# A change to a kernel

A Trainium2 kernel in raw Bass. Each change is traced through the code before it is run; then its result is given, and at the end why.

## The inputs

From the reference program:

~~~python
D_MODEL = 1024
BATCH = 1
SEQ = 256
DEPTH = 1
N_META = 16
NORM_EPS = 1e-6
DA_HEADS = 8
DA_HEAD_DIM = 64
DA_V_DIM = 2 * DA_HEAD_DIM
DA_QK = DA_HEADS * 2 * DA_HEAD_DIM
DA_V = DA_HEADS * DA_V_DIM
Q_BLOCK = 128
ALIBI_SLOPES = tuple(2.0 ** (-8.0 * (h + 1) / DA_HEADS) for h in range(DA_HEADS))
DN_HEADS = 8
DN_HEAD_DIM = 128
DN_QK = DN_HEADS * DN_HEAD_DIM
DN_V = DN_HEADS * DN_HEAD_DIM
DN_CONV = 4
DN_CHUNK = 64
N_GROUPS = 4
EXPERTS_PER_GROUP = 8
N_EXPERTS = N_GROUPS * EXPERTS_PER_GROUP
D_EXPERT = 256
TOP_K = 2
IN_SIZES = (DA_QK, DA_QK, DA_V, DN_QK, DN_QK, DN_V, DN_V, DN_HEADS, DN_HEADS, D_MODEL, D_MODEL)
IN_OFFSETS = tuple(int(s) for s in np.cumsum(IN_SIZES)[:-1])
W_IN_COLS = int(sum(IN_SIZES))
kernel_name = "hybrid_diffattn_gdn_hmoe_block"
F32 = jnp.float32
~~~

The reference program's inputs, by name, type and shape:

~~~text
x: float32 [1, 256, 1024]
meta_tokens: float32 [16, 1024]
norm1_w: float32 [1, 1024]
w_in: float32 [1, 1024, 9232]
lambda_q1: float32 [1, 64]
lambda_k1: float32 [1, 64]
lambda_q2: float32 [1, 64]
lambda_k2: float32 [1, 64]
da_subln_w: float32 [1, 128]
dn_conv_w: float32 [1, 4, 3072]
dn_A_log: float32 [1, 8]
dn_dt_bias: float32 [1, 8]
dn_norm_w: float32 [1, 128]
w_branch_attn: float32 [1, 1024, 1024]
w_branch_dn: float32 [1, 1024, 1024]
w_out: float32 [1, 1024, 1024]
norm2_w: float32 [1, 1024]
router_group_w: float32 [1, 1024, 4]
router_group_b: float32 [1, 4]
router_expert_w: float32 [1, 1024, 32]
router_expert_b: float32 [1, 32]
expert_w_gate: float32 [1, 32, 1024, 256]
expert_w_up: float32 [1, 32, 1024, 256]
expert_w_down: float32 [1, 32, 256, 1024]
final_norm_w: float32 [1024]
~~~

## The kernel

This version passes the check below. Parts that the changes do not touch are left out, as marked.

~~~python
from contextlib import ExitStack
import math
import concourse.bass as bass
from concourse import mybir
P = 128
D = 1024
NC = D // P
Q = P // 2
META = 16
SEQ = 256
L = META + SEQ
TT = SEQ // P
H = 8
# ... lines 14 to 22 left out
UNIT = 2048
# ... lines 24 to 32 left out
W_COL = dict(aq=0, ak=1024, av=2048, dq=3072, dk=4096, dv=5120, gate=6144, ga=7184, gb=8208)
BA_COL = 7168
KINDS = ["ak", "av", "aq", "dq", "dk", "dv", "gate", "ga", "ya", "gb", "yd", "out"]
TILES = [(kind, j) for kind in KINDS for j in range(8)]
FIRST = {kind: 8 * i for i, kind in enumerate(KINDS)}
SPLIT = [n for n, (kind, _) in enumerate(TILES) if kind != "out"]
AHEAD = 2
NSPLIT = AHEAD + 2
TSLOTS = 6
# ... lines 42 to 46 left out
def hybrid_block(nc, x, meta_tokens, norm1_w, w_in, lambda_q1, lambda_k1, lambda_q2, lambda_k2, da_subln_w,
# ... lines 48 to 50 left out
    with ExitStack() as ctx:
        def sem(name):
            return ctx.enter_context(nc.semaphore(name))
# ... lines 54 to 75 left out
        w_hi = [rounded(f"w_hi{i}", TSLOTS * UNIT + i * D, NC, P) for i in range(NSPLIT)]
# ... lines 77 to 119 left out
        dqT, dkT = new(H, L), new(H, L)
        dv_start = top[0]
        dv_tok, dvT_meta, dkT_meta = new(TT, H, P), new(H, META), new(H, META)
# ... lines 123 to 129 left out
        NPREP = 3
        dist, bias = new(TT, L), new(NPREP, L)
# ... lines 132 to 152 left out
        yd_hi, yd_lo = rounded("yd_hi", zone, H, SEQ), rounded("yd_lo", zone + 2048, H, SEQ)
        gateT = rounded("gateT", top[0], H, SEQ, F32)
        new(H * SEQ)
        mix_lo = rounded("mix_lo", top[0], NC, SEQ)
        gaT = new(H, SEQ)
        gbT = at(yaT_start, H, SEQ)
        mixT = gaT
        um = at(zone + 8 * 512, H, P)
        h_tok = at(uT_start, TT, D)
        u2_start = uT_start + 2 * UNIT + UNIT + 288
        u2T = at(u2_start, NC, SEQ)
        u2, u2T_all = at(u2_start, TT, D), at(dqk_start, NC, SEQ)
        top[0] = zone + UNIT
        r_w = at(uT_start + TT * D, NC, 36)
        down_twin = [at(u2_start + TT * D, UNIT), at(uT_start, UNIT), at(zone + 2 * UNIT, UNIT), at(zone + UNIT, UNIT)]
        r_b, norm2_pc = at(u2_start + TT * D + UNIT, 36), at(u2_start + TT * D + UNIT + 36, NC)
        ssq_part = new(TT, 4)
        lg, me, me2, e1, e2 = new(TT, 36), new(TT, 32), new(TT, 32), new(TT, 32), new(TT, 32)
        cum, asg = new(TT, 32), new(TT, 32)
        gsel, gd, pen, pen_cum = new(TT, 4), new(TT, 4), new(TT, 4), new(TT, 4)
        assert top[0] <= zone + 2 * UNIT
        top[0] = uT_start + TT * D
        eq, comb, rank, ovf = (new(TT, 32) for _ in range(4))
        sc, ovcnt = new(12, TT), new(2)
        ovi = new(1).bitcast(I32)
        assert top[0] <= uT_start + TT * D + NC * 36
        mix_hi = rounded("mix_hi", zone + 2 * UNIT, NC, SEQ)
        top[0] = zone + 3 * UNIT
        hid, hidT = new(D_EXPERT), new(2, P)
        xg, pickT = at(shapes, NC, P), at(u2_start + TT * D + UNIT + 36 + NC, TT, P)
        assert shapes + D <= shapes_end and u2_start + TT * D + UNIT + 36 + NC + TT * P <= yaT_start
        ftmp, fhT = at(4 * UNIT, SEQ), at(5 * UNIT, 2, SEQ)
        dsb = at(shapes, D)
        junk = dsb
        fnorm_b = at(3 * UNIT, D)
        last_gate_twin = new(UNIT)
        after_experts = -(-top[0] // 8) * 8
        gate_up_twin = [at(yaT_start, UNIT), at(yaT_start + UNIT, UNIT), at(after_experts, UNIT), at(after_experts + UNIT, UNIT),
                        at(u2_start - 2 * UNIT, UNIT), at(u2_start - UNIT, UNIT), last_gate_twin]
        result, osq2 = at(yaT_start, TT, D), at(u2_start - 2 * UNIT, TT, D)
        assert u2_start - 2 * UNIT >= uT_start + TT * D + NC * 36 and u2_start + TT * D + UNIT + 36 + NC <= yaT_start
        assert zone == yaT_start + UNIT and after_experts >= zone + 4096 and after_experts + 2 * UNIT <= FLOATS
        vec_in, wba_in, small_in = sem("vec_in"), sem("wba_in"), sem("small_in")
        x_in = [sem("x_in0"), sem("x_in1"), sem("x_in_meta")]
        h_in, norms_in, stored = sem("h_in"), sem("norms_in"), sem("stored")
        slot_in = [sem(f"slot_in{i}") for i in range(SLOTS)]
        twin_in = {i: sem(f"twin_in{i}") for i in TWINS}
        ident_ready, const_ready = sem("ident_ready"), sem("const_ready")
        vec_T, vec_ready = sem("vec_T"), sem("vec_ready")
        rs_halved, k_meta, k_own = sem("rs_halved"), sem("k_meta"), sem("k_own")
        ssq_ready, var_ready, rstd_ready, xn_ready = sem("ssq_ready"), sem("var_ready"), sem("rstd_ready"), sem("xn_ready")
        xT_ready, uT_ready = sem("xT_ready"), sem("uT_ready")
        ba_ready, ba_meta_ready, ba_spread, ba_logits = sem("ba_ready"), sem("ba_meta_ready"), sem("ba_spread"), sem("ba_logits")
        g_exp, g_ready, gc_ready, gc_copied, gate_cols = sem("g_exp"), sem("g_ready"), sem("gc_ready"), sem("gc_copied"), sem("gate_cols")
        cols_dve, lam_dot, lam_exp = sem("cols_dve"), sem("lam_dot"), sem("lam_exp")
        tile_ready, tile_copied, mixed = sem("tile_ready"), sem("tile_copied"), sem("mixed")
        tr_ready, tr_copied = sem("tr_ready"), sem("tr_copied")
        bias_ready, scores_ready, biased, exp_ready, w_ready = (sem("bias_ready"), sem("scores_ready"), sem("biased"), sem("exp_ready"), sem("w_ready"))
        o_ready, osq_ready, oss_ready = sem("o_ready"), sem("osq_ready"), sem("oss_ready")
        conv_ready, csig, silu_ready, csq_ready, css_ready, rs_ready, qk_ready, spread_ready, o_copied = (sem("conv_ready"), sem("csig"), sem("silu_ready"), sem("csq_ready"), sem("css_ready"), sem("rs_ready"), sem("qk_ready"), sem("spread_ready"), sem("o_copied"))
        gate_ready = sem("gate_ready")
        w_hi_ready, w_lo_ready, u_hi, u_lo = sem("w_hi_ready"), sem("w_lo_ready"), sem("u_hi"), sem("u_lo")
        yd_hi_ready, yd_lo_ready = sem("yd_hi_ready"), sem("yd_lo_ready")
        ya_hi_ready, ya_lo_ready, mix_hi_ready, mix_lo_ready = sem("ya_hi_ready"), sem("ya_lo_ready"), sem("mix_hi_ready"), sem("mix_lo_ready")
        out_hi_ready, out_lo_ready = sem("out_hi_ready"), sem("out_lo_ready")
        dn_pe = [sem("dn_pe_a"), sem("dn_pe_b")]
        dn_dve = [sem("dn_dve_a"), sem("dn_dve_b")]
        dn_act = [sem("dn_act_a"), sem("dn_act_b")]
        dn_pool = [sem("dn_pool_a"), sem("dn_pool_b")]
        dve_step, act_step, pool_step = sem("dve_step"), sem("act_step"), sem("pool_step")
        ssq2_ready, var2_ready, rstd2_ready, u2_ready, hT_ps, hT_ready = (
            sem(n) for n in ("ssq2_ready", "var2_ready", "rstd2_ready", "u2_ready", "hT_ps", "hT_ready"))
        f_u2T_ps, f_u2T = sem("f_u2T_ps"), sem("f_u2T")
        logits_ready, r_exp_in, r_exp, assigned, ranked, routed = (sem("logits_ready"), sem("r_exp_in"), sem("r_exp"), sem("assigned"), sem("ranked"), sem("routed"))
        rank_ready, comb_ready, ovf_ready, ov_sum, ov_flag = sem("rank_ready"), sem("comb_ready"), sem("ovf_ready"), sem("ov_sum"), sem("ov_flag")
        picked, gathered, xg_a, xg_d, g_sig, hid_ready, hidT_ps, hidT_ready, down_a, down_d, combined = (
            sem(n) for n in ("picked", "gathered", "xg_a", "xg_d", "g_sig", "hid_ready", "hidT_ps", "hidT_ready",
                             "down_a", "down_d", "combined"))
        gate_used, up_used, down_used, pick_made, hid_step, f_step = sem("gate_used"), sem("up_used"), sem("down_used"), sem("pick_made"), sem("hid_step"), sem("f_step")
        f_in, f_h, f_sig, f_hT, f_y, f_acc, f_sum = (sem(n) for n in ("f_in", "f_h", "f_sig", "f_hT", "f_y", "f_acc", "f_sum"))
# ... lines 233 to 238 stand in the diff
        w_gate_e = expert_w_gate[0].rearrange("e (p c) f -> p e (c f)", c=NC)
        w_up_e = expert_w_up[0].rearrange("e (p c) f -> p e (c f)", c=NC)
        w_down_r = expert_w_down[0].rearrange("e (p c) n -> p e (c n)", c=2)
        w_down_c = expert_w_down[0].rearrange("e (p c) n -> p e c n", c=2)
        w_down_e = expert_w_down[0].rearrange("e (c p) n -> p e c n", p=P)
# ... lines 244 to 252 stand in the diff
            return unit(u)[:, :, half * P:(half + 1) * P]
        def low_of(n):
            u, half = divmod(n, 2)
            return ring_lo[u % TSLOTS][:, :, half * P:(half + 1) * P]
        def split_high(q):
            src = split_source(nc.scalar, q)
            if q >= NSPLIT:
# ... lines 260 to 268 stand in the diff
            q = SPLIT.index(n)
            return [q + AHEAD] if q + AHEAD < len(SPLIT) else []
        def row(v, n):
            return v.rearrange("a n -> (a n)").unsqueeze(0).broadcast_to([P, n])
        def gate_up_in(s, odd):
            return gate_up_twin[s] if odd and s in TWINS else ring[:, s, :]
        def gate_up(s, odd):
            return gate_up_in(s, odd).rearrange("p (c f) -> p c f", c=NC)
        def down_in(e, odd):
            return down_twin[e] if odd and NC + e in TWINS else ring[:, NC + e, :]
        def down_of(e, odd):
            return down_in(e, odd).rearrange("p (c n) -> p c n", c=2)
        ARRIVAL = (2, 0, 1)
        TOKENS = [slice(META + t * P, META + (t + 1) * P) for t in range(TT)] + [slice(0, META)]
        BY_DVE = ("ya", "yd", "out")
        def wait_tile_out(eng, n):
            kind = TILES[n][0]
            same = [i for i in range(n + 1) if (TILES[i][0] in BY_DVE) == (kind in BY_DVE)]
            eng.wait_ge(mixed if kind in BY_DVE else tile_copied, len(same))
        ATT_UNITS = H * TT
        SLOTS_A = 24 + 2
        UNIT_SLOT = [i - 7 for i in range(7)] + [2 * i for i in range(ATT_UNITS - 7)]
        FIRST_SLOT = UNIT_SLOT[0]
        def unit_at(m):
            return UNIT_SLOT.index(m) if m in UNIT_SLOT else None
        def head_at(m):
            i = unit_at(m)
            return i // TT if i is not None and i % TT == TT - 1 else None
        def tap(k, c):
            return vec[:, V_CONV + k * 3 * H + c:V_CONV + k * 3 * H + c + 1]
        def spread_bank(h):
            return bank[5 + h % 2]
        def merge_rows(a, width):
            return a.unsqueeze(2).broadcast_to([P, a.shape[1], width])
        TR = []
        for h in range(H):
            TR.append(("v", h))
        for m in range(FIRST_SLOT, SLOTS_A):
            if unit_at(m - 2) is not None:
                TR.append(("w", unit_at(m - 2)))
            if m >= 16 + 2 and m - 2 < 24:
                TR.append(("dv", m - 2 - 16))
        TR_NO = {k: i for i, k in enumerate(TR)}
        STEPS = ["s0", "s1", "s2", "s3", "s4", "s5", "s6", "s7", "t1", "x2", "t2", "x3", "t3", "v", "o", "q"]
        META_STEPS = ["s0", "s1", "s2", "s3", "s4", "s5", "s6", "s7", "w", "m"]
        GROUPS = [[("meta", 0, s)] for s in META_STEPS]
        for s in STEPS[:-1]:
            GROUPS.append([(0, 0, s), (0, 1, s)])
        GROUPS += [[(1, 0, "s0"), (1, 1, "s0")], [(0, 0, "q"), (0, 1, "q")]]
        for s in STEPS[1:]:
            GROUPS.append([(1, 0, s), (1, 1, s)])
        DN = [k for group in GROUPS for k in group]
        SIGNALS = {
            "dve": {"s0": ("masked", "a0"), "s1": ("a",), "s2": ("a16",), "s3": ("a2", "p"), "s4": ("a4",), "s5": ("a8",), "s6": ("t16",),
                    "s7": ("kd", "bv"), "t1": ("t32",), "x2": ("r",), "t2": ("t64",), "x3": ("x3",), "t3": ("t128",), "w": ("um",),
                    "m": ("m",), "o": ("state", "sumsq"), "q": ("normed",)},
            "act": {"s0": ("decay", "grow"), "s2": ("at",), "s3": ("a2",), "s4": ("a4",), "s5": ("a8",), "s7": ("x1", "tt"),
                    "x2": ("x2",), "v": ("v",), "m": ("m",), "o": ("sq", "kept"), "q": ("root",)},
            "pool": {"s2": ("q_scaled",), "s5": ("off",), "q": ("gated",)},
        }
        NOT_META, NOT_CHUNK, NOT_LAST = ("p", "grow", "x1", "q_scaled", "off"), ("bv",), ("kd", "state")
        def signals(engine, t, step):
            if engine == "pe":
                return [step]
            skip = NOT_META if t == "meta" else NOT_CHUNK + (NOT_LAST if t == TT - 1 else ())
            return [name for name in SIGNALS[engine].get(step, ()) if name not in skip]
        def count_of(engine, t, c, name):
            made = [(chunk, name_) for chunk, chain, step in DN if chain == c for name_ in signals(engine, chunk, step)]
            return made.index((t, name)) + 1
        def wait_dn(eng, engine, t, c, name):
            eng.wait_ge({"pe": dn_pe, "dve": dn_dve, "act": dn_act, "pool": dn_pool}[engine][c], count_of(engine, t, c, name))
        def small(c, i, half):
            return work[c][i].rearrange("p h (a e) -> p a (h e)", a=1)[:, 0, half * 4 * Q:(half + 1) * 4 * Q].rearrange("p (h e) -> p h e", e=Q)
        def diagonal(a, q):
            return a[q * Q:(q + 1) * Q, :, q * Q:(q + 1) * Q]
        every, first_half, rest = slice(None), slice(0, H // 2), slice(H // 2, H)
        RESULTS = [[(every, every, slice(0, SEQ - P)), (every, first_half, slice(SEQ - P, SEQ))],
                   [(every, rest, slice(SEQ - P, SEQ))]]
        AFTER = 4
        filler = list(range(FIRST["dq"] + SLOTS_A, FIRST["yd"] - AFTER))
        after = list(range(FIRST["yd"] - AFTER, FIRST["yd"]))
# ... lines 350 to 385 left out
        def _(sp):
            sp.dma_start(xin[0:META, 2, :], meta_tokens).then_inc(x_in[2], 16)
            def load_unit(first_expert, odd, s):
                signal = (twin_in if odd and s in TWINS else slot_in)[s]
                if s < NC:
                    e, m = divmod(s, 2)
                    src, dst = (w_gate_e, w_up_e)[m], gate_up_in(s, odd)
                else:
                    e = s - NC
                    src, dst = w_down_r, down_in(e, odd)
                sp.dma_start(dst, src[:, bass.ds(first_expert + e, 1), :].rearrange("p a x -> p (a x)")).then_inc(signal, 16)
            for t in range(TT):
                sp.dma_start(xin[:, t, :], x[0, t * P:(t + 1) * P, :]).then_inc(x_in[t], 16)
            for u in range(N_UNITS):
# ... lines 400 to 402 left out
                src = branch_v[kind] if kind in branch_v else w_in_v
                c0 = (0 if kind in branch_v else W_COL[kind]) + j * P
                sp.dma_start(unit(u), src[:, :, c0:c0 + 2 * P]).then_inc(slot_in[u % TSLOTS], 16)
# ... lines 406 to 411 left out
                if u == FIRST["gate"] // 2 + 4:
# ... lines 413 to 465 left out
            def load_last(first_expert):
# ... lines 467 to 470 left out
                for half in range(2):
                    cols = slice(half * 512, (half + 1) * 512)
# ... lines 473 to 491 left out
                if t:
                    sp.wait_ge(out_a, 1)
                sp.dma_start(out[0, t * P:(t + 1) * P, :], result[:, t, :]).then_inc(stored, 16)
            sp.wait_ge(stored, 16 * TT)
        @block.gpsimd
        def _(pool):
            n_step = [0]
            def link(ins):
                n_step[0] += 1
                ins.then_inc(pool_step, 1)
                pool.wait_ge(pool_step, n_step[0])
            def select(o, i, pattern, op, fill, base, mult):
                return pool.affine_select(out=o, in_=i, pattern=pattern, compare_op=op, fill=fill,
                                          base=base, channel_multiplier=mult)
            link(pool.memset(ones, 1.0))
            select(ident, ones, [[-1, P]], ALU.is_equal, 0.0, 0, 1).then_inc(ident_ready, 1)
            pool.memset(c_eps, EPS)
            pool.memset(one_of, 0.0)
            for keep in (keep4, keep32):
                link(pool.memset(keep, 1.0))
                pool.memset(keep[:, :, 0:1], 0.0)
            pool.memset(c_one, 1.0)
            link(pool.memset(causal_add, 0.0))
            select(tri, ones, [[1, P]], ALU.is_ge, 0.0, 0, -1)
            select(strict, ones, [[1, P]], ALU.is_gt, 0.0, 0, -1)
            link(select(causal_add, causal_add, [[1, P]], ALU.is_ge, NEG, 0, -1))
            def blocks(dst, src, size, fill=0.0):
                v = dst.rearrange("p (b s) -> p b s", s=size)
                w = src.rearrange("p (b s) -> p b s", s=size)
                link(select(v, w, [[-size, P // size], [0, size]], ALU.is_ge, fill, 0, 1))
                link(select(v, v, [[size, P // size], [0, size]], ALU.is_ge, fill, size - 1, -1))
            blocks(block16, ones, META)
            blocks(tri16, tri, META)
            blocks(causal_add16, causal_add, META, NEG)
            for q in range(2):
                rows, cols = slice(q * Q, (q + 1) * Q), slice(q * Q, (q + 1) * Q)
                pool.tensor_copy(ident_c[rows, :], ident[rows, cols])
                link(pool.tensor_copy(block16_c[rows, :], block16[rows, cols]))
                link(pool.memset(off32_c[rows, :], 0.0))
                for b in range(2):
                    half = slice(q * Q + 32 * b, q * Q + 32 * b + 32)
                    link(pool.memset(off32_c[half, 32 * b:32 * b + 32], 1.0))
                link(pool.tensor_scalar(off64_c[rows, :], off32_c[rows, :], -1.0, 1.0, ALU.mult, ALU.add))
                link(pool.tensor_tensor(off32_c[rows, :], off32_c[rows, :], block16_c[rows, :], ALU.subtract))
            link(pool.tensor_copy(own_head, block16.rearrange("p (b s) -> p b s", s=META)[:, :, 0]))
            pool.tensor_copy(spread16[0:META, :].rearrange("p (b s) -> p b s", s=META),
                             ident[0:META, 0:META].unsqueeze(1).broadcast_to([META, H, META]))
            pool.wait_ge(xn_ready, 3)
            pool.iota(slot_no.bitcast(I32), [[1, CAP]], base=0, channel_multiplier=0)
            for t in range(TT):
                pool.iota(dist[:, t, :].bitcast(I32), [[1, L]], base=-(META + t * P), channel_multiplier=-1)
            pool.memset(v_meta, 0.0)
            for i in range(2):
                pool.memset(wT[:, i, 0, :], 0.0)
            for i in range(2):
                pool.memset(cbuf[:, i, 0:CONV - 1], 0.0)
            for i in range(2):
                pool.memset(one_of[:, 16 * i:16 * i + 1], 1.0)
            pool.memset(c_rs, 0.5 * math.log(P) + math.log(1.0 - LAMBDA_INIT))
            pool.memset(c_mean_eps, EPS * P)
            pool.memset(c_q, EPS * P * 1e-6)
            group = ident.rearrange("p (g r) -> p g r", r=32)
            pool.tensor_tensor(pair_f[:, 0:4], group[:, :, 0], group[:, :, 16], ALU.add)
            link(pool.tensor_tensor(low_rows, ident[:, 16:17], ident[:, 48:49], ALU.add))
            link(pool.tensor_tensor(low_rows, low_rows, ident[:, 80:81], ALU.add))
            link(pool.tensor_tensor(low_rows, low_rows, ident[:, 112:113], ALU.add))
            link(pool.tensor_scalar(low_rows, low_rows, -1.0, None, ALU.mult))
            link(pool.memset(rsum, 0.0))
            pool.tensor_copy(slot_no, slot_no.bitcast(I32))
            link(pool.tensor_copy(dist, dist.bitcast(I32)))
            for t in range(TT):
                last = select(dist[:, t, :], dist[:, t, :], [[-1, L]], ALU.is_ge, NEG, META + t * P, 1)
            last.then_inc(const_ready, 1)
            def att_prep(i):
                h, t = divmod(i, TT)
                b = i % NPREP
                if i == 0:
                    pool.wait_ge(const_ready, 1)
                if i >= NPREP:
                    pool.wait_ge(biased, i - NPREP + 1)
# ... lines 572 to 581 stand in the diff
                if t == "meta":
                    return
                if s == "s2":
                    wait_dn(pool, "pe", t, c, "s2")
                    wait_dn(pool, "act", t, c, "grow")
                    q = dqT[:, hs, META + t * P:META + (t + 1) * P]
                    pool.tensor_tensor(q, q, w[7], ALU.mult).then_inc(dn_pool[c], 1)
                elif s == "s5":
                    wait_dn(pool, "pe", t, c, "s5")
                    wait_dn(pool, "act", t, c, "at")
                    pool.tensor_tensor(small(c, 4, 0), small(c, 6, 1), off32_c.unsqueeze(1).broadcast_to([P, 4, Q]), ALU.mult)
                    pool.tensor_tensor(small(c, 4, 1), small(c, 6, 1), off64_c.unsqueeze(1).broadcast_to([P, 4, Q]),
                                       ALU.mult).then_inc(dn_pool[c], 1)
                elif s == "q":
                    wait_dn(pool, "dve", t, c, "normed")
                    y = gateT[:, hs, t * P:(t + 1) * P]
                    pool.tensor_tensor(y, y, w[5], ALU.mult).then_inc(dn_pool[c], 1)
            for what, arg in BEHIND:
                if what == "dn":
                    dn(*arg)
            pool.wait_ge(yd_lo_ready, 2)
            pool.wait_ge(tile_ready, FIRST["gb"] + 8)
            pool.dma_start(norm2_pc, norm2_w[0].rearrange("(p c) -> p c", c=NC)).then_inc(norms_in, 16)
            pool.dma_start(r_w[:, :, 0:4], router_group_w[0].rearrange("(c p) n -> p c n", p=P)).then_inc(norms_in, 16)
            pool.dma_start(r_w[:, :, 4:36], router_expert_w[0].rearrange("(c p) n -> p c n", p=P)).then_inc(norms_in, 16)
            pool.dma_start(r_b[:, 0:4], row(router_group_b, 4)).then_inc(norms_in, 16)
            pool.dma_start(r_b[:, 4:36], row(router_expert_b, 32)).then_inc(norms_in, 16)
            pool.wait_ge(rank_ready, 1)
            pool.tensor_scalar(eq, rank, float(CAP), None, ALU.is_ge).then_inc(routed, 1)
            pool.wait_ge(routed, 1)
            pool.wait_ge(comb_ready, 1)
            pool.tensor_tensor(ovf, eq, comb, ALU.mult).then_inc(ovf_ready, 1)
        @block.tensor
        def _(pe):
            pe.wait_ge(ident_ready, 1)
            def keep_clock(ps, times, src=ident):
                for _ in range(times):
                    pe.matmul(ps[:, 0:P], ident, src, start=True, stop=True)
            keep_clock(bank[1], 10)
            for i, t in enumerate(ARRIVAL):
                rows = P if t < TT else META
                pe.wait_ge(xn_ready, i + 1)
                for c in range(NC):
                    last = pe.transpose(bank[2 + 2 * t + c // 4][:, (c % 4) * P:(c % 4) * P + rows],
                                        xin[0:rows, t, c * P:(c + 1) * P], ident[0:rows, 0:rows])
                last.then_inc(xT_ready, 1)
                if t == 0:
                    pe.wait_ge(vec_in, 16 * 5)
                    pe.transpose(bank[0][:, 0:N_VEC], vec_rows[0:N_VEC, :], ident[0:N_VEC, 0:N_VEC]).then_inc(vec_T, 1)
                keep_clock(bank[1], (2, 13, 5)[t])
            def ba_logit_products():
                pe.wait_ge(wba_in, 16)
                for t in range(3):
                    rows, c0 = (P, META + t * P) if t < TT else (META, 0)
                    for c in range(NC):
                        last = pe.matmul(bank[2][0:rows, 16 * t:16 * t + 16], uT[:, c, c0:c0 + rows], w_ba[:, c, :],
                                         start=(c == 0), stop=(c == NC - 1))
                last.then_inc(ba_ready, 1)
            def tile(n, chunks=range(NC)):
                kind, j = TILES[n]
                u, half = divmod(n, 2)
                if n in SPLIT:
                    q = SPLIT.index(n)
                    hi, lo = w_hi[q % NSPLIT], low_of(n)
                if chunks[0] == 0:
                    if n in SPLIT:
                        wait_split(pe, q)
                    else:
                        pe.wait_ge(slot_in[u % TSLOTS], 16 * (u // TSLOTS + 1))
                    if n >= 2:
                        wait_tile_out(pe, n - 2)
                ps = bank[n % 2]
                if kind == "out":
                    t, i = j % 2, j // 2
                    pe.wait_ge(out_lo_ready, i + 1)
                    for c in chunks:
                        if j == 0:
                            pe.wait_ge(mix_lo_ready, c + 1)
                        for k, (a, b) in enumerate(((mix_hi, out_hi), (mix_hi, out_lo), (mix_lo, out_hi))):
                            last = pe.matmul(ps[:, 0:SEQ], a[:, c, t * P:(t + 1) * P], b[i][:, c, :],
                                             start=(c == 0 and k == 0), stop=(c == NC - 1 and k == 2))
                else:
# ... lines 664 to 671 left out
                    else:
                        s_hi, s_lo = (uT_hi, uT_lo) if kind in ("ak", "av", "dq", "dk", "dv") else (uT_hi[:, :, META:], uT_lo[:, :, META:])
                    for c in chunks:
                        for i, (a, b) in enumerate(((hi, s_hi), (hi, s_lo), (lo, s_hi))):
# ... lines 676 to 683 left out
            def tr_values(h, key, src, with_meta):
                tr_free(key)
                if with_meta:
                    pe.transpose(bank[4][0:META, 0:P], src[:, 0:META], ident)
                for t in range(TT):
                    last = pe.transpose(bank[4][:, (t + 1) * P:(t + 2) * P], src[:, META + t * P:META + (t + 1) * P], ident)
                last.then_inc(tr_ready, 1)
            def first_tile():
                pe.wait_ge(w_hi_ready, 1)
                pe.wait_ge(u_hi, 3)
                for i, (a, b) in enumerate(((w_hi[0], uT_hi), (low_of(0), uT_hi), (w_hi[0], uT_lo))):
                    if i:
                        pe.wait_ge(w_lo_ready if i == 1 else u_lo, 1 if i == 1 else 3)
# ... lines 697 to 718 left out
            def decay_sums():
                pe.wait_ge(g_ready, 1)
                real, own = slice(0, 2 * H), slice(2 * H, NCOL)
# ... lines 722 to 725 left out
            def att_scores(i):
# ... lines 727 to 731 left out
                for m in range(2):
                    half = slice(64 * m, 64 * m + 64)
# ... lines 734 to 788 left out
            for m in range(FIRST_SLOT, SLOTS_A):
                tile(FIRST["dq"] + m)
                if m == FIRST_SLOT:
                    decay_sums()
                if unit_at(m) is not None:
                    att_scores(unit_at(m))
                key_sums(m)
                if unit_at(m - 2) is not None:
                    att_turn(unit_at(m - 2))
                if m >= 18 and m - 2 < 24:
                    h = m - 18
                    pe.wait_ge(silu_ready, m - 2 + 1)
                    tr_values(h, ("dv", h), acc[:, (m - 2) % NACC, :], False)
                if unit_at(m - 3) is not None:
                    att_out(unit_at(m - 3))
                if head_at(m - 4) in (3, 7):
                    att_ss(head_at(m - 4) // 4)
            def dn(t, c, s):
# ... lines 807 to 810 left out
                if (t, c, s) == DN[0]:
                    pe.wait_ge(tr_copied, len(TR))
                    pe.wait_ge(biased, ATT_UNITS)
                    pe.wait_ge(gate_cols, 2)
                    pe.wait_ge(k_meta, 1)
# ... lines 816 to 819 left out
                if t == "meta":
                    kT = lambda h: dkT_meta.rearrange("p h i -> p (h i)")
# ... lines 822 to 824 left out
                else:
                    cols = slice(META + t * P, META + (t + 1) * P)
                    kT = lambda h: dkT[:, 4 * c + h, cols]
# ... lines 828 to 832 left out
                def both(o, lhsT, rhs, quarters=(0, 1)):
                    for h in range(n):
                        for q in quarters:
                            rows = slice(q * Q, (q + 1) * Q)
# ... lines 837 to 851 left out
                elif s == "s1":
# ... lines 853 to 855 left out
                    for h in range(n):
                        for q in range(2):
                            rows = slice(q * Q, (q + 1) * Q)
# ... lines 859 to 1109 left out
        def _(act):
# ... lines 1111 to 1150 left out
            def tile_out(n):
# ... lines 1152 to 1166 left out
                elif kind in ("dq", "dk", "dv"):
                    c = n - FIRST["dq"]
# ... lines 1169 to 1173 left out
                    elif c >= NACC:
                        act.wait_ge(silu_ready, c - NACC + 1)
                    last = act.activation(acc[:, c % NACC, :], ps[:, 0:L], ACT.Copy, scale=tap(CONV - 1, c))
                else:
                    k = n - FIRST["gate"] if kind in ("gate", "ga") else n - FIRST["gb"] + 16
                    if k >= 2:
                        act.wait_ge(gate_ready, k - 1)
                    if kind == "gate":
# ... lines 1182 to 1213 left out
            for n in range(FIRST["aq"] + 1):
                for q in splits_at(n):
# ... lines 1216 to 1238 left out
            def conv_sig(c):
                act.wait_ge(conv_ready, c + 1)
                if c >= 2:
                    act.wait_ge(silu_ready, c - 1)
                act.activation(sg[:, c % 2, :], acc[:, c % NACC, :], ACT.Tanh).then_inc(csig, 1)
            def conv_sq(c):
                act.wait_ge(silu_ready, c + 1)
# ... lines 1246 to 1251 left out
                act.activation(csq[:, h % 2, META:L], dkT[:, h, META:L], ACT.Square).then_inc(csq_ready, 1)
# ... lines 1253 to 1262 left out
            for m in range(FIRST_SLOT, SLOTS_A):
                tile_out(FIRST["dq"] + m)
# ... lines 1265 to 1270 left out
                if 18 <= m < 26:
                    act.wait_ge(silu_ready, m - 2 + 1)
                    act.activation(dvT_meta[:, m - 18, :], acc[:, (m - 2) % NACC, 0:META], ACT.Copy)
                if unit_at(m - 2) is not None:
                    tr_out(("w", unit_at(m - 2)))
                if m == 18:
                    act.wait_ge(k_meta, 1)
                    act.activation(ksq_meta, dkT_meta.rearrange("p h i -> p (h i)"), ACT.Square).then_inc(csq_ready, 1)
                if 18 <= m < 26:
                    tr_out(("dv", m - 18))
                for n in {ROOTS - 2: (m, m + 1), ROOTS - 1: (m + 1, m + 2), ROOTS: (), ROOTS + 1: ()}.get(m, (m,)):
                    for q in splits_at(FIRST["dq"] + n):
                        split_high(q)
                if unit_at(m) is not None:
                    att_exp(unit_at(m))
                if head_at(m - 3) is not None:
# ... lines 1287 to 1345 left out
            for what, arg in BEHIND:
                if what == "split":
                    for q in splits_at(arg):
# ... lines 1349 to 1353 left out
                elif what == "ya_split":
                    heads = slice(2 * arg, 2 * arg + 2)
                    act.wait_ge(qk_ready, 2 * arg + 2)
                    act.activation(ya_hi[:, heads, :], yaT[:, heads, :], ACT.Copy).then_inc(ya_hi_ready, 1)
                elif what == "result":
                    wait_dn(act, "pool", TT - 1, arg, "gated")
                    for part in RESULTS[arg]:
                        last = act.activation(yd_hi[part], gateT[part], ACT.Copy)
# ... lines 1362 to 1372 left out
            for j in range(NC):
                for q in splits_at(FIRST["yd"] + j):
# ... lines 1375 to 1382 left out
            def root(into, ready, src, k):
                link(act.activation(into[:, k:k + 1], src[:, k:k + 1], ACT.Ln))
# ... lines 1385 to 1451 left out
        def _(dve):
# ... lines 1453 to 1485 left out
            def low_of_tokens(t):
                dve.wait_ge(uT_ready, ARRIVAL.index(t) + 1)
                dve.wait_ge(u_hi, ARRIVAL.index(t) + 1)
                tt(uT_lo[:, :, TOKENS[t]], uT[:, :, TOKENS[t]], uT_hi[:, :, TOKENS[t]].bitcast(F32), ALU.subtract).then_inc(u_lo, 1)
# ... lines 1490 to 1502 left out
            own = slice(2 * H, NCOL)
# ... lines 1504 to 1533 left out
            def decay_sums():
# ... lines 1535 to 1538 left out
                tt(kdec, gc2[:, 1, :], gc2[:, 0, :], ALU.subtract).then_inc(gc_copied, 1)
# ... lines 1540 to 1542 left out
            def split_lows(n):
                for q in splits_at(n):
# ... lines 1545 to 1555 left out
            def silu(c):
# ... lines 1557 to 1561 left out
                dst = dqT[:, c, :] if c < H else dkT[:, c - H, :] if c < 2 * H else a
                stt(dst, s_, 1.0, a, ALU.add, ALU.mult).then_inc(silu_ready, 1)
# ... lines 1564 to 1566 left out
            def att_bias(i):
# ... lines 1568 to 1573 left out
                for m in range(2):
                    last = dve.tensor_tensor_reduce(prob[:, i % 2, m, 0:nk], bank[2 + m][:, 0:nk], bias[:, i % NPREP, 0:nk], -SCALE, 3e38,
# ... lines 1576 to 1592 left out
            def weights_and_conv(i, m):
                if i is not None:
                    att_w(i)
                if 0 <= m < 24:
                    wait_tile_out(dve, FIRST["dq"] + m)
                    mark(conv_tap(0, m))
                if i is not None:
# ... lines 1600 to 1606 left out
                if i is not None:
# ... lines 1608 to 1613 left out
            def tile_out(n):
                kind, j = TILES[n]
                ps = bank[n % 2][:, 0:SEQ]
                if kind in ("gate", "ga", "gb"):
                    k = n - FIRST["gate"] if kind in ("gate", "ga") else n - FIRST["gb"] + 16
                    wait_tile_out(dve, n)
                    s_ = gs[:, k % 2, :]
                    if kind == "gate":
# ... lines 1622 to 1647 left out
            for m in range(FIRST_SLOT, SLOTS_A):
# ... lines 1649 to 1651 left out
                weights_and_conv(unit_at(m - 1), m)
                if unit_at(m) is not None:
                    att_bias(unit_at(m))
                if m < 22:
                    split_lows(FIRST["dq"] + m)
                if head_at(m - 3) is not None:
# ... lines 1658 to 1664 left out
                if m >= 24:
                    tile_out(FIRST["dq"] + m)
                if m >= 22:
                    split_lows(FIRST["dq"] + m)
            def dn(t, c, s):
# ... lines 1670 to 1674 left out
                hs = slice(4 * c, 4 * c + 4)
# ... lines 1676 to 1734 left out
                elif s == "t2":
                    of_pe()
                    tt(T[0:Q], Zs[0:Q], T[0:Q], ALU.add)
                    for q in range(2):
                        rows = slice(q * Q, (q + 1) * Q)
# ... lines 1740 to 1767 left out
            for what, arg in BEHIND:
# ... lines 1769 to 1774 left out
                elif what == "ya_split":
                    heads = slice(2 * arg, 2 * arg + 2)
                    dve.wait_ge(ya_hi_ready, arg + 1)
                    tt(ya_lo[:, heads, :], yaT[:, heads, :], ya_hi[:, heads, :].bitcast(F32), ALU.subtract).then_inc(ya_lo_ready, 1)
                elif what == "result":
                    wait_dn(dve, "pool", TT - 1, arg, "gated")
                    dve.wait_ge(yd_hi_ready, arg + 1)
                    for part in RESULTS[arg]:
                        last = tt(yd_lo[part], gateT[part], yd_hi[part].bitcast(F32), ALU.subtract)
# ... lines 1784 to 1790 left out
            def mix_low(j):
                dve.wait_ge(mix_hi_ready, j + 1)
                tt(mix_lo[:, j, :], mixT[:, j, :], mix_hi[:, j, :].bitcast(F32), ALU.subtract).then_inc(mix_lo_ready, 1)
            def out_low(i):
                dve.wait_ge(out_hi_ready, i + 1)
                tt(out_lo[i], unit(FIRST["out"] // 2 + i), out_hi[i].bitcast(F32), ALU.subtract).then_inc(out_lo_ready, 1)
# ... lines 1797 to 1845 left out
            tt(gd, lg[:, :, 0:4], wide(sc_(0), 4), ALU.subtract).then_inc(r_exp_in, 1)
            tt(sc_(4), sc_(2), sc_(1), ALU.subtract).then_inc(r_exp_in, 1)
# ... lines 1848 to 1919 left out
            cols = [slice(half * 512, (half + 1) * 512) for half in range(2)]
# ... lines 1921 to 1958 left out
~~~

## The check

Each version is built for the chip and then run in the instruction-level simulator with its race detector on. The run must end, and the outputs must be finite and agree with the reference within bounds. A version can fail by a data race, a semaphore race, a deadlock, NaN or inf, wrong values, a read of memory that it has not written, or a refusal by the build. The simulator fills memory that was never written with NaN and refuses most reads of bytes that still belong to an earlier tile.

## Change 1, to the kernel above

~~~diff
--- before.py
+++ after.py
@@ -233,6 +233,7 @@
         ssq3_ready, var3_ready, rstd3_ready, out_ready = sem("ssq3_ready"), sem("var3_ready"), sem("rstd3_ready"), sem("out_ready")
         weighted, out_a = sem("weighted"), sem("out_a")
         last_in, half_sum = sem("last_in"), sem("half_sum")
+        w_lo_second = sem("w_lo_second")
         w_in_v = w_in[0].rearrange("(c p) n -> p c n", p=P)
         branch_v = {k: w[0].rearrange("(c p) n -> p c n", p=P)
                     for k, w in (("ya", w_branch_attn), ("yd", w_branch_dn), ("out", w_out))}
@@ -244,9 +245,12 @@
         f_down = ring[:, 2, :].rearrange("p (c n) -> p c n", c=2)
         def unit(u):
             return ring[:, u % TSLOTS, :].rearrange("p (c n) -> p c n", c=NC)
+        SHARED = range(FIRST["dq"], FIRST["gate"])
         def wait_split(eng, q):
             eng.wait_ge(w_hi_ready, q + 1)
             eng.wait_ge(w_lo_ready, q + 1)
+            if q in SHARED:
+                eng.wait_ge(w_lo_second, q - SHARED.start + 1)
         def split_source(eng, q):
             u, half = divmod(SPLIT[q], 2)
             eng.wait_ge(slot_in[u % TSLOTS], 16 * (u // TSLOTS + 1))
@@ -260,9 +264,15 @@
                 nc.scalar.wait_ge(tile_ready, SPLIT[q - NSPLIT] + 1)
             nc.scalar.activation(w_hi[q % NSPLIT], src, ACT.Copy).then_inc(w_hi_ready, 1)
         def split_low(q):
-            src = split_source(nc.vector, q)
+            src, hi, lo = split_source(nc.vector, q), w_hi[q % NSPLIT], low_of(SPLIT[q])
             nc.vector.wait_ge(w_hi_ready, q + 1)
-            nc.vector.tensor_tensor(low_of(SPLIT[q]), src, w_hi[q % NSPLIT].bitcast(F32), ALU.subtract).then_inc(w_lo_ready, 1)
+            part = slice(0, NC // 2 if q in SHARED else NC)
+            nc.vector.tensor_tensor(lo[:, part], src[:, part], hi[:, part].bitcast(F32), ALU.subtract).then_inc(w_lo_ready, 1)
+        def split_low_second(q):
+            src, hi, lo = split_source(nc.gpsimd, q), w_hi[q % NSPLIT], low_of(SPLIT[q])
+            nc.gpsimd.wait_ge(w_hi_ready, q + 1)
+            part = slice(NC // 2, NC)
+            nc.gpsimd.tensor_tensor(lo[:, part], src[:, part], hi[:, part].bitcast(F32), ALU.subtract).then_inc(w_lo_second, 1)
         def splits_at(n):
             if n not in SPLIT:
                 return []
@@ -572,10 +582,18 @@
                 nk = META + (t + 1) * P
                 pool.tensor_scalar(bias[:, b, 0:nk], dist[:, t, 0:nk], 2.0 ** (-(h + 1)) / SCALE, 0.0,
                                    ALU.mult, ALU.add).then_inc(bias_ready, 1)
-            for i in range(ATT_UNITS):
+            for i in range(NPREP):
                 att_prep(i)
-            pool.wait_ge(silu_ready, 2 * H)
-            pool.tensor_copy(dkT_meta, dkT[:, :, 0:META]).then_inc(k_meta, 1)
+            for m in range(FIRST_SLOT, SLOTS_A):
+                i = unit_at(m)
+                if i is not None and i + NPREP < ATT_UNITS:
+                    att_prep(i + NPREP)
+                for q in splits_at(FIRST["dq"] + m):
+                    if q in SHARED:
+                        split_low_second(q)
+                if m == 18:
+                    pool.wait_ge(silu_ready, 2 * H)
+                    pool.tensor_copy(dkT_meta, dkT[:, :, 0:META]).then_inc(k_meta, 1)
             def dn(t, c, s):
                 w = work[c]
                 hs = slice(4 * c, 4 * c + 4)
~~~

### Trace

**Step 1. The hunks, in order.**
- Hunk 1 adds one semaphore, `w_lo_second`.
- Hunk 2 adds `SHARED = range(FIRST["dq"], FIRST["gate"])`. `wait_split` gains a wait on `w_lo_second` for q in that range.
- Hunk 3 narrows `split_low` on the Vector engine to chunks 0-3 for shared q. It adds `split_low_second` on GpSimd for chunks 4-7, which reads `unit(u)` and `w_hi[q % NSPLIT]`, writes `low_of` and increments `w_lo_second`.
- Hunk 4 changes the Pool order: three `att_prep` calls first, then a slot loop that holds `att_prep(i + NPREP)`, `split_low_second` and, at m == 18, the `dkT_meta` copy that raises `k_meta`.

**Step 2. Index arithmetic.** Each kind has 8 tiles: ak 0-7, av 8-15, aq 16-23, dq 24-31, dk 32-39, dv 40-47, gate from 48, and out from 88. `SPLIT` drops only the last kind, so q equals n. `SHARED` is 24..47, and `splits_at(n)` returns `[n + 2]`. At Pool slot m the call is `splits_at(24 + m)`, so q = 26 + m. Shared q therefore run from m = -2 (q = 24) to m = 21 (q = 47), which is 24 increments. The PE wait for q is q - 23: 1 for q = 24, 12 for q = 35, 24 for q = 47. Only Pool increments the semaphore, in q order, so the counts agree.

**Step 3. Do the two halves cover the tile?** `NC` is 8. The Vector engine writes `slice(0, 4)` and GpSimd writes `slice(4, 8)`. For unshared q the Vector engine writes all 8. The halves are disjoint, and `tile` calls `wait_split(pe, q)` before it reads `lo`. Coverage is complete.

**Step 4. Is the new GpSimd instruction legal and fed?** All three operands are SBUF tiles, so the rule that GpSimd cannot touch PSUM is not met. `split_source(nc.gpsimd, q)` waits for the DMA at `16 * (u // TSLOTS + 1)`, the full count for that fill. The high half is waited for with `w_hi_ready, q + 1`. The Trainium skill does not say whether a GpSimd write in the rounded dtype is refused; the declaration of `ring_lo` is left out.

**Step 5. Can GpSimd overwrite an old low slot still in use?** `ring_lo[u % TSLOTS]` was last used 12 tiles earlier. `split_high(q)` waits `tile_ready, SPLIT[q - NSPLIT] + 1`, that is, for tile q - 4. The Pool write comes after `w_hi_ready` reaches q + 1, hence after tile q - 4, and matmuls complete in program order. That wait covers the reuse. For `w_hi` itself, tile q - 4 also had to pass `w_lo_second`, so the Pool read of the old high tile is finished too.

**Step 6. Can the DMA refill `unit(u)` under the Pool read?** The refill's wait is in lines 400 to 402, which are left out. If it goes through `wait_split`, the Pool read is now covered; if it waits for `w_lo_ready` alone, it is not. The printed lines do not decide this.

**Step 7. The `att_prep` reorder.** `UNIT_SLOT` is -7..-1 for units 0..6, then 0, 2, ..., 16 for units 7..15. At m = -7 Pool runs `att_prep(3)`, which waits `biased >= 1`; the Vector engine's `att_bias(0)` runs in slot -7 and needs `bias_ready` only from the earlier three. At m = -2, unit 5, `att_prep(8)` waits `biased >= 6`, from slot -2. The last is unit 12 at m = 10, giving `att_prep(15)`. All 16 preps are made, and each wait is met by the same slot's bias step. No cycle arises here.

**Step 8. First and middle trips of the split.** At m = -2 Pool waits `w_hi_ready >= 25`, and ScalarE's slot -2 calls `split_high(24)`, whose own wait is tile 20. At m = 5, q = 31, the same holds with tile 27. PE consumes q = 24 + m at slot m, two slots after it was made. No printed ScalarE line in these slots waits for Pool directly.

**Step 9. The slot m = 18 on Pool.** Program order there is the split loop first, q = 26 + 18 = 44: `nc.gpsimd.wait_ge(w_hi_ready, q + 1)`, which is 45. Only afterwards come `pool.wait_ge(silu_ready, 2 * H)` and the copy with `.then_inc(k_meta, 1)`. Thus `k_meta` needs `w_hi_ready` to reach 45.

**Step 10. The same slot on ScalarE.** Is `w_hi` 44 made before ScalarE asks for `k_meta`? The body at m = 18 has `act.wait_ge(k_meta, 1)` for `ksq_meta`, and later in the body the loop `for n in {...}.get(m, (m,))` that calls `split_high`. With the default `(m,)`, n = 18 gives `splits_at(42) = [44]`. ScalarE is then stopped at `k_meta >= 1` before it issues `split_high(44)`, while Pool is stopped at `w_hi_ready >= 45` before it raises `k_meta`. Each engine's queue is in order, so neither can go on. In the old code Pool waited only for `silu_ready` there, so no such loop existed.

**Step 11. Does the `ROOTS` table move q = 44 earlier?** `ROOTS` is defined in a left-out part. Slot ROOTS-2 takes m and m+1, and slot ROOTS-1 takes m+1 and m+2. So n = 18 comes before slot 18 only for `ROOTS` of 17, 18 or 19. For 20, slot 18 takes 18 and 19, still after the `k_meta` wait; above 20 the order is unchanged.
The printed schedule bears on the value. `ksq_meta` is squared only at slot 18 and must be summed by PE before a root. `att_ss` for the second head group runs on PE at `head_at(m - 4)` equal to 7, that is m = 20. A roots slot that serves both lies at 20 or later. This is an inference from printed lines, not a reading of the constant.

**Step 12. Can anything else break the circle?** `k_meta` has this one printed increment, and `w_hi_ready` is raised by `split_high`, on ScalarE. The Vector engine can finish silu up to c = 15, since tile 39 needs only earlier splits, so `silu_ready` is not the blocker. PE would run through slot 19 at most, since tile 44 waits on `w_hi_ready`. Nothing outside the pair releases them.

**Step 13. Weighing.** The counts, coverage, slot reuse and prep order hold. The circle between Pool and ScalarE in slot 18 would be met on every schedule unless `ROOTS` is 17 to 19, which the attention sums at slot 20 make unlikely. The unseen refill wait is a weaker possibility of a race, and the rounded write on GpSimd a weaker one of a refusal. The forecast is a deadlock: ScalarE waiting for `k_meta`, Pool waiting for `w_hi_ready` to reach 45.

Verdict before the run: it deadlocks (chance of passing: 9 in 100).

### Result

The version deadlocked.

~~~text
DeadlockException: Deadlock detected!
simulate(): machine quiescent with 13 timeline(s) still parked — deadlock:
  Core 0: ACT waits for PL, PL waits for ACT.
  The program has branches, so an instruction said to be still to come may never run.
  Core 0: ACT is stuck at I-6188 (Activation, kernel.py:1296): k_meta (Sem137) is 0 and must be >= 1. PL I-626 (TensorCopy, kernel.py:596) would add 1, but comes 1 instruction after I-624, where PL is stuck.
  Core 0: PL is stuck at I-624 (TensorTensor, kernel.py:275): w_hi_ready (Sem180) is 44 and must be >= 45. ACT I-6195 (Activation, kernel.py:265) would add 1, but comes 5 instructions after I-6188, where ACT is stuck; 43 more instructions would add to it.
  Core 0: DVE is st
~~~

## Trying a fix

Steps 9 and 10 found this circle. ACT's stuck line is the `ksq_meta` square awaiting `k_meta`; Pool's is `split_low_second(44)` awaiting `w_hi_ready >= 45`. Making the `dkT_meta` copy before slot 18's split cuts Pool's half. The message is cut at DVE.

~~~diff
--- before.py
+++ after.py
@@ -589,10 +589,10 @@
                 if i is not None and i + NPREP < ATT_UNITS:
                     att_prep(i + NPREP)
+                if m == 18:
+                    pool.wait_ge(silu_ready, 2 * H)
+                    pool.tensor_copy(dkT_meta, dkT[:, :, 0:META]).then_inc(k_meta, 1)
                 for q in splits_at(FIRST["dq"] + m):
                     if q in SHARED:
                         split_low_second(q)
-                if m == 18:
-                    pool.wait_ge(silu_ready, 2 * H)
-                    pool.tensor_copy(dkT_meta, dkT[:, :, 0:META]).then_inc(k_meta, 1)
             def dn(t, c, s):
                 w = work[c]
~~~

Pool now needs only 16 `silu_ready` counts before raising `k_meta`. The sixteenth comes from tile 39, whose shared split was made earlier, so ScalarE can pass its wait and make high tile 44. All 24 shared increments remain. The remaining risk is the left-out wait before `unit(u)` is refilled: if it bypasses `wait_split`, a race may appear. The `eng` parameter suggests that it does not, so passing is likely. Chance of passing: 85 in 100.

The patched version passed the check.

The run confirms that issuing the copy first removes the circle, and the patched version passed the check; it was not run on a chip. The patch cures the fault and keeps both halves of the split. The Pool half of q = 44 now stands behind the copy, as it must, since ScalarE makes high tile 44 only after its `k_meta` wait. The copy itself still stands behind slot 17's wait for `w_hi_ready >= 44`, besides the 16 `silu_ready` counts; the message of the failed run shows that count reached. The forecast's reading of the refill wait from `eng` was a guess at left-out lines.

## Why change 1 failed

The rule that decides the case comes from the code's in-order engine programs: an increment issued behind a wait cannot help to release that wait. Before the change Pool waited only for `silu_ready` between its last `att_prep` and the `k_meta` copy, and for nothing that ScalarE makes after its own `k_meta` wait.

A chip would hang too (not run): the Trainium skill's page on debugging hangs lists unsatisfiable semaphore waits as a cause, and its PSUM page says ScalarE and GpSimd queues are strict FIFO.

The trace in hindsight. The forecast was right, and steps 9 and 10 decided it. Step 11 rested on an inference about the left-out `ROOTS`; the message, which places ACT's next `w_hi_ready` increment after its `k_meta` wait, rules out 17, 18 and 19. Step 4's doubt about a GpSimd write in the rounded dtype is settled for the build and simulator, since the version was built and simulated. Step 6's refill wait stays unseen, but the patched version keeps the same split lines and met no race in the simulator.

To carry over. When a wait is inserted into an engine's program, find the increments that release it and the waits that those stand behind, directly or through other engines. Check that none of those waits needs an increment that the first engine issues only after the new wait.
